# A change to a kernel

A Trainium2 kernel in raw Bass. Each change is traced through the code before it is run; then its result is given, and at the end why.

## The inputs

From the reference program:

~~~python
D_MODEL = 4096
BATCH = 1
SEQ = 256
DEPTH = 2
MIX_WIDTH = D_MODEL
BRANCH = MIX_WIDTH // 4
S5_GROUP = 16
S5_GROUPS = BRANCH // S5_GROUP
S5_STATE = 64
S5_DT_MIN = 1e-3
S5_DT_MAX = 1e-1
MLA_NOPE = 128
MLA_ROPE = 64
MLA_V = 128
MLA_HEADS = BRANCH // MLA_V
MLA_Q_RANK = D_MODEL * 3 // 16
MLA_KV_RANK = D_MODEL // 8
ROPE_THETA = 10000.0
Q_BLOCK = 128
NEG_INF = -1e30
GLA_HEADS = 4
GLA_DV = BRANCH // GLA_HEADS
GLA_DK = GLA_DV // 2
GLA_GATE_RANK = 16
GLA_TAU = 16.0
GLA_CHUNK = 64
LRU_BLOCKS = 8
LRU_BLOCK_W = BRANCH // LRU_BLOCKS
LRU_CONV = 4
LRU_C = 8.0
NORM_EPS = 1e-6
IN_SIZES = (BRANCH, BRANCH,
            MLA_Q_RANK, MLA_KV_RANK, MLA_ROPE, BRANCH,
            GLA_HEADS * GLA_DK, GLA_HEADS * GLA_DK, BRANCH,
            GLA_GATE_RANK, BRANCH,
            BRANCH, BRANCH)
IN_COLS = 7 * BRANCH + MLA_Q_RANK + MLA_KV_RANK + MLA_ROPE + 2 * GLA_HEADS * GLA_DK + GLA_GATE_RANK
kernel_name = "hybrid_s5_mla_gla_rglru_parallel_heads"
~~~

The reference program's inputs, by name, type and shape:

~~~text
x: float32 [1, 256, 4096]
positions: int32 [1, 256]
norm_g: float32 [2, 4096]
w_in: float32 [2, 4096, 9552]
s5_lambda_re: float32 [2, 64, 64]
s5_lambda_im: float32 [2, 64, 64]
s5_b_re: float32 [2, 64, 64, 16]
s5_b_im: float32 [2, 64, 64, 16]
s5_c_re: float32 [2, 64, 16, 64]
s5_c_im: float32 [2, 64, 16, 64]
s5_d: float32 [2, 64, 16]
s5_log_dt: float32 [2, 64]
s5_w_glu: float32 [2, 1024, 1024]
s5_b_glu: float32 [2, 1024]
s5_out_g: float32 [2, 1024]
mla_q_norm_g: float32 [2, 768]
mla_kv_norm_g: float32 [2, 512]
mla_w_uq: float32 [2, 768, 1536]
mla_w_uk: float32 [2, 512, 1024]
mla_w_uv: float32 [2, 512, 1024]
mla_out_g: float32 [2, 1024]
gla_w_gate: float32 [2, 16, 512]
gla_b_gate: float32 [2, 512]
gla_out_g: float32 [2, 1024]
lru_conv_w: float32 [2, 4, 1024]
lru_conv_b: float32 [2, 1024]
lru_w_a: float32 [2, 8, 128, 128]
lru_b_a: float32 [2, 1024]
lru_w_x: float32 [2, 8, 128, 128]
lru_b_x: float32 [2, 1024]
lru_lambda: float32 [2, 1024]
lru_out_g: float32 [2, 1024]
w_out: float32 [2, 4096, 4096]
final_g: float32 [4096]
~~~

## The kernel

This version passes the check below. Parts that the changes do not touch are left out, as marked.

~~~python
import numpy as np
import concourse.bass as bass
from concourse import mybir
from contextlib import ExitStack
P = 128
L = 2
T = 256
D = 4096
KT = D // P
BR = D // 4
G8 = BR // P
QR, KVR, ROPE = D * 3 // 16, D // 8, 64
CQ, CKV = QR // P, KVR // P
CC = 256
CH_HALF = KT // 2
# ... lines 16 to 25 left out
Y_GLU = {3: 0, 5: 1, 6: 2, 7: 3, 9: 4, 10: 5, 13: 6, 14: 7}
Y_OUT = {0: 8, 1: 9, 4: 10, 5: 11, 10: 12, 11: 13, 12: 14, 13: 15}
# ... lines 28 to 41 left out
def trunk(nc, w, x, pos, const, small, pg_in, s5raw, mlaw_d, mixw_d, wg2_d, out):
# ... lines 43 to 45 left out
    with ctx:
# ... lines 47 to 200 left out
        def _(pe):
# ... lines 202 to 240 left out
            with pe.Fori(0, L) as l:
# ... lines 242 to 279 left out
                with pe.Fori(0, G8) as g:
                    it = l * G8 + g
                    n0, h0 = n_l + N_GATE + g * CH_PAIR, h_l + H_GATE + g * 2
                    def s5_in(j):
                        if j == 0:
                            pe.wait_ge(us_ready, it + 1)
                            pe.wait_ge(mix_loaded, it * 16 + 16)
                        pe.wait_ge(bu_read, it * 4 + (j + 1))
                        r = slice(32 * j, 32 * j + 32)
                        mm(ps[:, B_BU, 0:T], mixw[r, 2, :], us[r, :], start=True, stop=True)
                        mm(ps[:, B_BU, T:], mixw[r, 3, :], us[r, :], start=True, stop=True).then_inc(bu_ready, 1)
                    def s5_out(j):
                        if j == 0:
                            pe.wait_ge(cprime_ready, it + 1)
                            pe.wait_ge(iter_done, it + 1)
                        pe.wait_ge(state_ready, it * 4 + (j + 1))
                        o = ps[32 * j:32 * j + 32, B_Y, 0:T]
                        mm(o, cprime[:, 0, j, :], xx[:, 0, :], start=True, stop=False)
                        mm(o, cprime[:, 1, j, :], xx[:, 1, :], start=False, stop=True).then_inc(state_used, 1)
# ... lines 299 to 316 left out
                        for k in range(CKV):
                            mm(ps[:, B_A, 0:T], mlaw[:, P * k:P * k + P], zb[:, Z_CKV + k, :],
                               start=(k == 0), stop=(k == CKV - 1))
                        for b in range(2):
                            for k in range(CKV):
                                last = mm(ps[:, B_A, T + P * b:T + P * b + P], zb[:, Z_CKV + k, P * b:P * b + P],
                                          mlaw[:, KVR + P * k:KVR + P * k + P], start=(k == 0), stop=(k == CKV - 1))
                        last.then_inc(kv_ready, 1)
                    def mla_scores():
                        pe.wait_ge(kv_copied, it + 1)
                        for b in range(2):
                            o = ps[:, B_A, P * b:P * b + P * (b + 1)]
                            mm(o, qn[:, P * b:P * b + P], kv[:, 0, 0:P * (b + 1)], start=True, stop=False)
                            last = mm(o, qr[:, P * b:P * b + P], kext[:, 0:P * (b + 1)], start=False, stop=True)
                        last.then_inc(sc_ready, 1)
                    def mla_turn():
                        pe.wait_ge(probn_ready, it + 1)
                        for b in range(3):
                            last = nc.tensor.transpose(ps[:, B_A, P * b:P * b + P], prob[:, b, :], kc[:, K_ID:K_ID + P])
                        last.then_inc(pt_ready, 1)
                    def mla_out():
                        pe.wait_ge(pt_copied, it + 1)
                        mm(ps[:, B_A, 0:P], kv[:, 1, 0:P], probt[:, 0, :], start=True, stop=True)
                        mm(ps[:, B_A, P:T], kv[:, 1, 0:P], probt[:, 1, :], start=True, stop=False)
                        mm(ps[:, B_A, P:T], kv[:, 1, P:T], probt[:, 2, :], start=False, stop=True).then_inc(o_ready, 1)
                    def gla_gate():
                        pe.wait_ge(wg2_loaded, it * 16 + 16)
                        pe.wait_ge(lru_act, it + 2)
                        mm(ps[:, B_B, 0:T], wg2[64:80, :], kg[64:80, :], start=True, stop=True).then_inc(la_ready, 1)
                    def gla_scores():
                        pe.wait_ge(qk_ready, it + 1)
                        pe.wait_ge(ym_ready, it + 2)
                        for b in range(2):
                            mm(ps[:, B_A, P * b:P * b + P], ki[:, P * b:P * b + P], qd[:, P * b:P * b + P],
                               start=True, stop=True)
                        for b in range(2):
                            last = nc.tensor.transpose(ps[:, B_A, T + P * b:T + P * b + P], ke[:, P * b:P * b + P],
                                                       kc[:, K_ID:K_ID + P])
                        last.then_inc(att_ready, 1)
                    def gla_states():
                        pe.wait_ge(ket_copied, it + 1)
                        pe.wait_ge(cum_ready, it + 1)
                        pe.wait_ge(vs_ready, it + 1)
                        for c in (0, 2, 1):
                            if c == 1:
                                pe.wait_ge(kvs_ready, it * 2 + 1)
                            r = slice(64 * (c % 2), 64 * (c % 2) + 64)
                            last = mm(ps[:, B_B, P * c:P * c + P], probt[r, c // 2, :], vs[r, c // 2, :],
                                      start=True, stop=True)
                            if c:
                                last.then_inc(kvs_ready, 1)
                    def gla_out():
                        pe.wait_ge(att_masked, it + 1)
                        pe.wait_ge(st_ready, it + 2)
                        for b in range(2):
                            mm(ps[:, B_A, P * b:P * b + P], vs[:, b, :], attm[:, b, :], start=True, stop=True)
                            for c in (1,) if b == 0 else (2, 3):
                                r = slice(64 * c, 64 * c + 64)
                                last = mm(ps[:, B_A, r], st[:, c - 1, :], qd[:, r], start=False, stop=True,
                                          skip_group_check=True)
# ... lines 377 to 383 stand in the diff
                        if c % CH_HALF == 0:
                            pe.wait_ge(acc_read, h0 + (c // CH_HALF + 1))
                        chunk(n0, c, c // CH_HALF)
                        for step in steps.get(c, ()):
                            step()
                pe.wait_ge(iter_done, l * G8 + (G8 + 1))
                pe.wait_ge(yg_squared, l * G8 + G8)
                columns([(ssq[:, i, :],) for i in range(6)])
                for c in range(4 * CH_GLU):
                    if c % CH_GLU == 0:
                        pe.wait_ge(acc_read, h_l + (H_GLU + c // CH_GLU + 1))
                    if c < CH_GLU:
                        pe.wait_ge(glu_ready, l * 4 + (c + 1))
                    if c == 2:
                        spread([ps[:, B_BU, 0:T], ps[:, B_BU, T:], ps[:, B_A, 0:T], ps[:, B_A, T:],
                                ps[:, B_B, 0:T], ps[:, B_B, T:]], c_l + 3)
                    chunk(n_l + N_GLU, c, (c // CH_GLU) % 2, k0=24, nk=8)
                for c in range(CH_PAIR):
                    if c % CH_HALF == 0:
                        pe.wait_ge(acc_read, h_l + (H_OUT + c // CH_HALF + 1))
                    if c == 6:
                        pe.wait_ge(glu_squared, l * 4 + 4)
                        columns([(sx,)])
                    if c == 9:
                        spread([ps[:, B_Y, 0:T]], c_l + 4)
                    if c < CH_HALF:
                        pe.wait_ge(h_ready, l * 32 + (16 + c + 1))
                    chunk(n_l + N_OUT, c, c // CH_HALF)
                with pe.Fori(1, 8) as i:
                    n0, h0 = n_l + N_OUT + i * CH_PAIR, h_l + H_OUT + i * 2
                    for c in range(CH_PAIR):
                        if c % CH_HALF == 0:
                            pe.wait_ge(acc_read, h0 + (c // CH_HALF + 1))
                        chunk(n0, c, c // CH_HALF)
            pe.wait_ge(sx_ready, L + 1)
            pe.wait_ge(last_squared, L + 1)
            columns([(sx, ssq[:, 0, :], ssq[:, 1, :])])
            spread([ps[:, B_BU, 0:T]], 4 * L + 1)
        @block.scalar
        def _(act):
            own = Own(act, act_own)
            A = nc.scalar.activation
            EPS1, EPS4, HALF_PI, ONE = cst[:, 0:1], cst[:, 1:2], cst[:, 2:3], cst[:, 3:4]
            def hi(n0, c):
                s, d = (c + LOOK) % RAW, (c + LOOK) % W2
                act.wait_ge(raw_loaded[s], n0 * (16 // RAW) + 16 * ((c + LOOK) // RAW + 1))
                act.wait_ge(chunk_done, n0 + (c + LOOK + 1))
                A(w2[:, d, :, 0, :], raw[:, s, :, :], ACT.Copy).then_inc(hi_ready, 1)
            def evac(h0, half, n_done, tiles=2):
                act.wait_ge(chunk_done, n_done + W2)
                act.wait_ge(acc_read, h0 + 2)
                A(half_lo[:, 0:tiles, :], ps[:, 2 * half:2 * half + tiles, 0:T], ACT.Copy).then_inc(lo_copied, 1)
            def rms(count, cols, n, eps):
                act.wait_ge(cols_ready, count)
                A(ncol[:, 0:cols], ps[:, B_Y, 0:cols], ACT.Sqrt, bias=eps, scale=1.0 / n).then_inc(rms_ready, 1)
            def split_hi(k, count):
                act.wait_ge(hf_ready, count)
                A(hb[:, 2 * k:2 * k + 2, 0, :], hf[k % 3][:, :, :], ACT.Copy).then_inc(h_hi_ready, 1)
            act.dma_start(posi[:, :], pos.partition_broadcast(P)).then_inc(pos_loaded, 16)
            act.dma_start(sm_all[:, :, :], small).then_inc(small_loaded, 16)
            act.wait_ge(consts_made, 1)
            act.wait_ge(rope_made, 1)
            A(gb[0:64, :], ga[0:64, :], ACT.Abs).then_inc(act_prep, 1)
            act.wait_ge(act_prep, 1)
            A(rope[0:64, :], gb[0:64, :], ACT.Sin, bias=HALF_PI[0:64], scale=-1.0).then_inc(act_prep, 1)
            A(rope[64:96, :], ga[64:96, :], ACT.Sin, scale=-1.0).then_inc(act_prep, 1)
            A(rope[96:128, :], ga[96:128, :], ACT.Sin).then_inc(act_prep, 1)
            for i in range(8):
                act.wait_ge(x_loaded[i], 16)
                if i >= 2:
                    act.wait_ge(x_ready, i - 1)
                A(gs5[:, 4 * (i % 2):4 * (i % 2) + 4, :], zb[:, 4 * i:4 * i + 4, :], ACT.Square).then_inc(squares_made, 1)
                if i == 4:
                    act.dma_start(kc[:, :], const).then_inc(const_loaded, 16)
            for s in range(LOOK):
                act.wait_ge(raw_loaded[s], 16)
                act.wait_ge(chunk_done, s + 1)
                A(w2[:, s, :, 0, :], raw[:, s, :, :], ACT.Copy).then_inc(hi_ready, 1)
            act.dma_start(xres, zb[:, 0:KT, :]).then_inc(x_stored, 16)
            act.dma_start(pg_all[:, :, :, :], pg_in).then_inc(small_loaded, 16)
            act.dma_start(s5_all[:, :, :, :], s5raw).then_inc(small_loaded, 16)
            act.dma_start(mlaw[:, :], mlaw_d[0, :, 0:CQ * T]).then_inc(qw_loaded, 16)
            act.dma_start(mixw[:, :, :], mixw_d[0]).then_inc(mix_loaded, 16)
            act.dma_start(wg2[64:80, :], wg2_d[0]).then_inc(wg2_loaded, 16)
            act.sem_inc(yg_ready, 1)
            act.sem_inc(ym_ready, 1)
            act.sem_inc(lru_act, 1)
            act.sem_inc(tab_ready, 1)
            with act.Fori(0, L) as l:
                n_l, h_l, c_l = l * N_LAYER, l * H_LAYER, l * 4
                rms(c_l + 1, 2, D, EPS1)
                for c in range(CH_PAIR):
                    if c < CH_HALF:
                        split_hi(c, l * 32 + (c + 1))
                    hi(n_l, c)
                    if c % CH_HALF == CH_HALF - 1:
                        evac(h_l + c // CH_HALF, c // CH_HALF, n_l + (c + 1))
                with act.Fori(1, 8) as i:
                    n0, h0 = n_l + i * CH_PAIR, h_l + i * 2
                    for c in range(CH_PAIR):
                        hi(n0, c)
                        if c % CH_HALF == CH_HALF - 1:
                            evac(h0 + c // CH_HALF, c // CH_HALF, n0 + (c + 1))
                for c in range(CH_PAIR):
                    hi(n_l + 8 * CH_PAIR, c)
                    if c % CH_HALF == CH_HALF - 1:
                        evac(h_l + (16 + c // CH_HALF), c // CH_HALF, n_l + (8 * CH_PAIR + c + 1), 2 - c // CH_HALF)
                for c in range(2 * CH_PAIR):
                    hi(n_l + N_V, c)
                    if c % CH_HALF == CH_HALF - 1:
                        evac(h_l + (H_V + c // CH_HALF), (c // CH_HALF) % 2, n_l + (N_V + c + 1))
                    if c == 21:
                        act.wait_ge(cols_ready, c_l + 2)
                        A(ncol[:, 0:2], ps[:, B_Y, 0:2], ACT.Sqrt, bias=EPS1, scale=1.0 / QR)
                        A(ncol[:, 2:4], ps[:, B_Y, 2:4], ACT.Sqrt, bias=EPS1, scale=1.0 / KVR).then_inc(rms_ready, 1)
                    if c == 10:
                        act.wait_ge(pgl_dve, 3 * l + 1)
                        A(lru8[:, 1, :], lru8[:, 0, :], ACT.Exp, scale=-1.0).then_inc(pgl_act, 1)
                    if c == 34:
                        act.wait_ge(pgl_dve, 3 * l + 3)
                        A(s5[:, 8, :], s5[:, 7, :], ACT.Sin, scale=TWO_PI)
                        A(s5[:, 9, :], s5[:, 7, :], ACT.Sin, scale=TWO_PI / 2).then_inc(pgl_act, 1)
                with act.Fori(0, G8) as g:
                    it = l * G8 + g
                    n0, h0 = n_l + N_GATE + g * CH_PAIR, h_l + H_GATE + g * 2
                    def silu_set():
                        nc.scalar.preload_act_table_set("silu_and_others")
                    def tables(j):
                        act.wait_ge(nf_ready, it * 4 + (j + 1))
                        act.wait_ge(tab_used, it * 4 + (j + 1))
                        act.wait_ge(back_ready, it * 4 + (j + 1))
                        own.do(A(tau[:, :], nf[:, :], ACT.Abs))
                        own.do(A(tab[:, 1, :], nf[:, :], ACT.Sin, scale=TWO_PI))
                        own.do(A(tab[:, 2, :], nf[:, :], ACT.Sin, scale=-TWO_PI))
                        own.wait()
                        A(tab[:, 0, :], tau[:, :], ACT.Sin, bias=HALF_PI, scale=-TWO_PI).then_inc(tab_ready, 1)
                    def lru_tanh():
                        act.wait_ge(ri_ready, it + 1)
                        act.wait_ge(yl_ready, it + 1)
                        own.do(A(trti[:, 0, :], ps[:, B_B, 0:T], ACT.Tanh, bias=pg[:, C_HBA:C_HBA + 1], scale=0.5))
                        A(trti[:, 1, :], ps[:, B_B, T:], ACT.Tanh, bias=pg[:, C_HBX:C_HBX + 1],
                          scale=0.5).then_inc(lru_act, 1)
                        own.wait()
                        own.do(A(tw[:, :], trti[:, 0, :], ACT.Tanh, bias=pg[:, C_SP2:C_SP2 + 1],
                                 scale=pg[:, C_SP2:C_SP2 + 1]))
                    def lru_root():
                        own.wait()
                        own.do(A(sq[:, :], tw[:, :], ACT.Sqrt))
                    def lru_exp():
                        own.wait()
                        A(decay[:, :], trti[:, 0, :], ACT.Exp, bias=pg[:, C_NSP4:C_NSP4 + 1],
                          scale=pg[:, C_NSP4:C_NSP4 + 1]).then_inc(decays_ready, 1)
                    def mla_q():
                        act.wait_ge(q_ready, it + 1)
                        A(qn[:, :], ps[:, B_A, 0:T], ACT.Copy).then_inc(qn_ready, 1)
                        act.dma_start(mlaw[:, 0:2 * KVR], mlaw_d[it, :, CQ * T:]).then_inc(kvw_loaded, 16)
                    def mla_kv():
                        act.wait_ge(kv_ready, it + 1)
                        A(kv[:, :, :].rearrange("p a t -> p (a t)"), ps[:, B_A, :], ACT.Copy).then_inc(kv_copied, 1)
                        act.dma_start(mlaw[:, :], mlaw_d[it + 1, :, 0:CQ * T]).then_inc(qw_loaded, 16)
                    def mla_exp():
                        act.wait_ge(max_ready, it + 1)
                        own.do(A(prob[:, 0, :], prob[:, 0, :], ACT.Exp, bias=row[:, 2:3], scale=SCALE,
                                 accum_out=row[:, 4:5]))
                        A(prob[:, 1:3, :], prob[:, 1:3, :], ACT.Exp, bias=row[:, 3:4], scale=SCALE,
                          accum_out=row[:, 5:6]).then_inc(prob_ready, 1)
                    def mla_turn():
                        act.wait_ge(pt_ready, it + 1)
                        A(probt[:, :, :].rearrange("p a t -> p (a t)"), ps[:, B_A, 0:3 * P], ACT.Copy).then_inc(pt_copied, 1)
                    def mla_out():
                        act.wait_ge(o_ready, it + 1)
                        act.wait_ge(iter_done, it + 1)
                        A(ym[:, :], ps[:, B_A, 0:T], ACT.Copy).then_inc(ym_ready, 1)
                    def exp_set():
                        nc.scalar.preload_act_table_set("natural_log_exp_and_others")
                    def gla_gate():
                        act.wait_ge(la_ready, it + 1)
                        A(ga[:, :], ps[:, B_B, 0:T], ACT.Abs, bias=pg[:, C_GLAB:C_GLAB + 1]).then_inc(la_abs, 1)
                        act.wait_ge(la_abs, it + 1)
                        own.do(A(gb[:, :], ga[:, :], ACT.Exp, scale=-1.0))
                    def gla_ln():
                        own.wait()
                        A(gb[:, :], gb[:, :], ACT.Ln, bias=ONE).then_inc(la_act, 1)
                    def gla_decays():
                        act.wait_ge(cum_ready, it + 1)
                        own.do(A(ep[:, :], cum[:, :], ACT.Exp, scale=1.0 / TAU))
                        own.do(A(ga[:, :], cum[:, :], ACT.Exp, scale=-1.0 / TAU))
                    def gla_rest():
                        for c in range(4):
                            r = slice(64 * c, 64 * c + 64)
                            last = A(gb[:, r], cum[:, r], ACT.Exp, bias=tot[:, c:c + 1], scale=-1.0 / TAU)
                            if c < 3:
                                own.do(last)
                        last.then_inc(gla_exp, 1)
                    def gla_turn():
                        act.wait_ge(att_ready, it + 1)
                        A(probt[:, 0:2, :].rearrange("p a t -> p (a t)"), ps[:, B_A, T:], ACT.Copy).then_inc(ket_copied, 1)
                    def gla_out():
                        act.wait_ge(og_ready, it + 1)
                        act.wait_ge(iter_done, it + 1)
                        A(yg[:, :], ps[:, B_A, 0:T], ACT.Copy).then_inc(yg_ready, 1)
                    def next_mix():
                        act.wait_ge(bu_ready, it * 4 + 4)
                        act.wait_ge(cprime_ready, it + 1)
                        act.dma_start(mixw[:, :, :], mixw_d[it + 1]).then_inc(mix_loaded, 16)
                        act.dma_start(wg2[64:80, :], wg2_d[it + 1]).then_inc(wg2_loaded, 16)
                    def inputs():
                        act.wait_ge(iter_done, it + 1)
                        act.wait_ge(pg_ready, it + 1)
                        A(us[:, :], zb[:, g + Z_S5, :], ACT.Copy).then_inc(us_ready, 1)
                        A(xc[:, :], zb[:, g, :], ACT.Identity, bias=pg[:, C_CONVB:C_CONVB + 1],
                          scale=pg[:, C_CONV + 3:C_CONV + 4]).then_inc(xc_begun, 1)
                    def first_gates():
                        evac(h0, 0, n0 + CH_HALF)
                    def first_silu():
                        act.wait_ge(acc_read, h0 + 3)
                        A(gate[:, 0, :, :], gate[:, 0, :, :], ACT.Silu).then_inc(silu_ready, 1)
                    silu_set()
# ... lines 602 to 608 stand in the diff
                        hi(n0, c)
                        for step in steps.get(c, ()):
                            step()
                    evac(h0 + 1, 1, n0 + CH_PAIR)
                    act.wait_ge(acc_read, h0 + 4)
                    A(gate[:, 1, 0, :], gate[:, 1, 0, :], ACT.Silu).then_inc(silu_ready, 1)
                    own.do(A(gs5[:, g, :], gate[:, 1, 1, :], ACT.Silu))
                    own.restart()
                act.wait_ge(iter_done, l * G8 + (G8 + 1))
                act.wait_ge(chunk_done, n_l + (N_GLU + W2))
                for q in range(4):
                    z = zb[:, Z_S5 + 2 * q:Z_S5 + 2 * q + 2, :]
                    own.chain(A(z, z, ACT.Gelu_apprx_tanh))
                    A(hb[:, 24 + 2 * q:26 + 2 * q, 0, :], z, ACT.Copy).then_inc(gelu_done, 1)
                act.wait_ge(cols_ready, c_l + 3)
                A(ncol[:, 0:4], ps[:, B_Y, 0:4], ACT.Sqrt, bias=EPS1, scale=1.0 / BR)
                A(ncol[:, 4:12], ps[:, B_Y, 4:12], ACT.Sqrt, bias=EPS1, scale=1.0 / (BR // 4)).then_inc(rms_ready, 1)
                def glu_evac(m):
                    evac(h_l + (H_GLU + m), m % 2, n_l + (N_GLU + CH_GLU * (m + 1)))
                def glu_act(m):
                    act.wait_ge(acc_read, h_l + (H_GLU + m + 3))
                    own.do(A(gate[:, m % 2, 0, :], gate[:, m % 2, 0, :], ACT.Tanh,
                             bias=lru8[:, 5, 2 * m:2 * m + 1], scale=0.5))
                    A(gate[:, m % 2, 1, :], gate[:, m % 2, 1, :], ACT.Tanh,
                      bias=lru8[:, 5, 2 * m + 1:2 * m + 2], scale=0.5).then_inc(glu_tanh, 1)
                def glu_square(m):
                    act.wait_ge(y2_ready, l * 4 + (m + 1))
                    act.wait_ge(cols_ready, c_l + 3)
                    if m >= 2:
                        act.wait_ge(glu_squared, l * 4 + (m - 1))
                    A(ssq[:, 2 * (m % 2):2 * (m % 2) + 2, :], zb[:, Z_S5 + 2 * m:Z_S5 + 2 * m + 2, :],
                      ACT.Square).then_inc(y2_squared, 1)
                for c in range(4 * CH_GLU):
                    hi(n_l + N_GLU, c)
                    if c >= CH_GLU and c % CH_GLU == 0:
                        glu_evac(c // CH_GLU - 1)
                    if c >= CH_GLU and c % CH_GLU == 1:
                        glu_act(c // CH_GLU - 1)
                    if c >= CH_GLU and c % CH_GLU == 3:
                        glu_square(c // CH_GLU - 1)
                    if c in Y_GLU:
                        split_hi(Y_GLU[c], l * 32 + (16 + Y_GLU[c] + 1))
                def old_x(h, k):
                    act.dma_start(gate[:, h, :, :], xres[:, k, :]).then_inc(xold_loaded[h], 16)
                def out_evac(i, h):
                    evac(h_l + H_OUT + (i * 2 + h), h, n_l + N_OUT + (i * CH_PAIR + CH_HALF * (h + 1)))
                def out_store(i, h, more):
                    act.wait_ge(outx, l * 16 + (i * 2 + (h + 1)))
                    act.dma_start(xres[:, bass.ds(i * 4 + 2 * h, 2), :], zb[:, bass.ds(i * 4 + 2 * h, 2), :]).then_inc(x_stored, 16)
                    if more:
                        old_x(h, bass.ds(i * 4 + (4 + 2 * h), 2))
                for c in range(CH_PAIR):
                    hi(n_l + N_OUT, c)
                    if c == 0:
                        glu_evac(3)
                    if c == 1:
                        glu_act(3)
                    if c == 4:
                        act.wait_ge(x_stored, 16 * (16 * l + 1))
                        act.wait_ge(y2_ready, 4 * l + 4)
                        for h in range(2):
                            old_x(h, slice(2 * h, 2 * h + 2))
                    if c == 7:
                        rms(c_l + 4, 2, BR, EPS4)
                    if c in Y_OUT:
                        split_hi(Y_OUT[c], l * 32 + (16 + Y_OUT[c] + 1))
                    if c == 3:
                        glu_square(3)
                    if c == CH_HALF:
                        out_evac(0, 0)
                    if c == CH_HALF + 3:
                        out_store(0, 0, True)
                own.restart()
                def out_pair(i, more):
                    for c in range(CH_PAIR):
                        hi(n_l + N_OUT + i * CH_PAIR, c)
                        if c == 0:
                            out_evac(i - 1, 1)
                        if c == 3:
                            out_store(i - 1, 1, True)
                        if c == CH_HALF:
                            out_evac(i, 0)
                        if c == CH_HALF + 3:
                            out_store(i, 0, more)
                with act.Fori(1, 7) as i:
                    out_pair(i, True)
                out_pair(7, False)
                out_evac(7, 1)
                act.wait_ge(outx, l * 16 + 16)
                A(ssq[:, 0:2, :], zb[:, KT - 2:KT, :], ACT.Square).then_inc(last_squared, 1)
                out_store(7, 1, False)
            rms(4 * L + 1, 2, D, EPS1)
        @block.vector
        def _(dve):
            own = Own(dve, dve_own)
            V = nc.vector
            def lo(n0, c):
                s, d = (c + LOOK) % RAW, (c + LOOK) % W2
                dve.wait_ge(hi_ready, n0 + (c + LOOK + 1))
                V.tensor_tensor(w2[:, d, :, 1, :], raw[:, s, :, :], w2[:, d, :, 0, :].bitcast(F),
                                ALU.subtract).then_inc(w2_ready, 1)
            def evac(h0, half, dst, tiles=2):
                dve.wait_ge(lo_copied, h0 + 1)
                V.tensor_tensor(dst, half_lo[:, 0:tiles, :], ps[:, 2 * half:2 * half + tiles, T:],
                                ALU.add).then_inc(acc_read, 1)
            def reciprocals(count, cols):
                dve.wait_ge(rms_ready, count)
                V.reciprocal(rcol[:, 0:cols], ncol[:, 0:cols]).then_inc(rcol_ready, 1)
            def h_mul(c, n):
                if c >= 3:
                    dve.wait_ge(h_ready, n + (c - 2))
                for q in range(2):
                    k = 2 * c + q
                    last = V.scalar_tensor_tensor(out=hf[c % 3][:, q, :], in0=zb[:, k, :], scalar=sm[:, k:k + 1],
                                                  in1=ps[:, B_BU, 0:T], op0=ALU.mult, op1=ALU.mult)
                last.then_inc(hf_ready, 1)
            def y_mul(k, n):
                if k >= 3:
                    dve.wait_ge(h_ready, n + (k - 2))
                if k < 4:
                    src, r = zb[:, 2 * k:2 * k + 2, :], ps[:, B_BU, 0:T]
                elif k < 8:
                    q = k - 4
                    src = vb[:, 2 * q:2 * q + 2, :, :].rearrange("p g t d -> p g (t d)")
                    r = ps[:, B_A + q // 2, T * (q % 2):T * (q % 2) + T]
                elif k < 12:
                    src, r = ymla[:, 2 * k - 16:2 * k - 14, :], ps[:, B_BU, T:]
                else:
                    src, r = gs5[:, 2 * k - 24:2 * k - 22, :], ps[:, B_Y, 0:T]
                V.tensor_tensor(hf[k % 3][:, :, :], src, r.unsqueeze(1).to_broadcast([P, 2, T]),
# ... lines 739 to 774 left out
            with dve.Fori(0, L) as l:
# ... lines 776 to 810 left out
                    own.chain(V.tensor_tensor(p, p, t, ALU.mult))
                def square_up(dst, n, times):
                    p = rows(dst, n)
                    for _ in range(times):
                        own.chain(V.scalar_tensor_tensor(out=p, in0=p, scalar=2.0, in1=p, op0=ALU.add, op1=ALU.mult))
                def s5_relu():
                    own.do(V.tensor_scalar(rows(3), rows(0), 0.0, None, ALU.max))
                    own.chain(V.tensor_scalar(rows(4), rows(0), -1.0, 0.0, ALU.mult, ALU.max))
                    expm1_small(10, 3, 12, 2)
                def s5_dt():
                    own.chain(V.tensor_scalar(rows(10, 2), rows(10, 2), 1.0, None, ALU.add))
                    own.chain(V.reciprocal(rows(11), rows(11)))
                    own.chain(V.tensor_tensor(rows(3), rows(10), rows(11), ALU.mult))
                    own.chain(V.tensor_tensor(rows(4), rows(1), rows(3), ALU.mult))
                def s5_turns():
                    own.chain(V.tensor_tensor(rows(6), rows(2), rows(3), ALU.mult))
                    own.chain(V.tensor_scalar(rows(6), rows(6), 1.0 / (2 * np.pi), None, ALU.mult))
                    own.chain(V.tensor_scalar(rows(7), rows(6), MAGIC, None, ALU.add))
                    own.chain(V.tensor_scalar(rows(7), rows(7), -MAGIC, None, ALU.add))
                    V.tensor_tensor(rows(7), rows(6), rows(7), ALU.subtract).then_inc(pgl_dve, 1)
                def pcol(c):
                    return pgl[:, :, c:c + 4]
                def s5_scale():
                    dve.wait_ge(pgl_act, 2 * l + 2)
                    own.do(V.tensor_scalar(rows(10), rows(5), 1.0, None, ALU.add))
                    own.chain(V.tensor_tensor(rows(11), rows(9), rows(9), ALU.mult))
                    own.chain(V.scalar_tensor_tensor(out=rows(11), in0=rows(11), scalar=-2.0, in1=rows(10),
                                                     op0=ALU.mult, op1=ALU.mult))
                    own.chain(V.tensor_tensor(rows(11), rows(11), rows(5), ALU.add))
                    own.chain(V.tensor_tensor(rows(12), rows(10), rows(8), ALU.mult))
                    own.chain(V.tensor_tensor(rows(13), rows(1), rows(1), ALU.mult))
                    own.chain(V.tensor_tensor(rows(14), rows(2), rows(2), ALU.mult))
                    own.chain(V.tensor_tensor(rows(13), rows(13), rows(14), ALU.add))
                    own.chain(V.reciprocal(rows(13), rows(13)))
                def s5_scale2():
                    own.do(V.tensor_tensor(rows(14), rows(11), rows(1), ALU.mult))
                    own.do(V.tensor_tensor(rows(15), rows(12), rows(2), ALU.mult))
                    own.do(V.tensor_tensor(rows(16), rows(11), rows(2), ALU.mult))
                    own.chain(V.tensor_tensor(rows(17), rows(12), rows(1), ALU.mult))
                    own.do(V.tensor_tensor(rows(14), rows(14), rows(15), ALU.add))
                    own.chain(V.tensor_tensor(rows(16), rows(16), rows(17), ALU.subtract))
                    view = lambda a: s5[:, a, :].rearrange("p (g j) -> p g j", j=4)
                    own.do(V.tensor_tensor(pcol(C_SR), view(14), view(13), ALU.mult))
                    own.do(V.tensor_tensor(pcol(C_NSI), view(16), view(13), ALU.mult))
                    own.do(V.tensor_copy(pcol(C_R), view(10)))
                    V.tensor_copy(pcol(C_F0), view(7)).then_inc(dve_prep, 1)
                def k_rotate():
                    dve.wait_ge(act_prep, 4)
                    dve.wait_ge(kperm_ready, l + 1)
                    V.tensor_tensor(qr[:, :], ps[:, B_A, 0:T], rope[:, :], ALU.mult).then_inc(krot_ready, 1)
                def k_keep():
                    dve.wait_ge(ksum_ready, l + 1)
                    V.tensor_copy(kext[:, :], ps[:, B_A, 0:T]).then_inc(kext_ready, 1)
                def latent(k):
                    if k == 0:
                        dve.wait_ge(rstd_ready, c_l + 2)
                    r = ps[:, B_B, 0:T] if k < CQ else ps[:, B_B, T:]
                    V.scalar_tensor_tensor(out=zb[:, Z_CQ + k, :], in0=zb[:, Z_CQ + k, :],
                                           scalar=sm[:, S_QG + k:S_QG + k + 1], in1=r, op0=ALU.mult,
                                           op1=ALU.mult).then_inc(latents_ready, 1)
                own.chain(V.tensor_copy(sm[:, :], sm_all[:, l, :]))
                reciprocals(c_l + 1, 2)
                dve.wait_ge(rstd_ready, c_l + 1)
                h_mul(0, l * 32)
                for c in range(CH_PAIR):
                    if c < CH_HALF - 1:
                        h_mul(c + 1, l * 32)
                    lo(n_l, c)
                    if c == CH_HALF - 1:
                        dve.wait_ge(x_stored, 16 * (16 * l + 1))
                    if c % CH_HALF == CH_HALF - 1:
                        h = c // CH_HALF
                        evac(h_l + h, h, zb[:, 2 * h:2 * h + 2, :])
                own.restart()
                with dve.Fori(1, 8) as i:
                    for c in range(CH_PAIR):
                        lo(n_l + i * CH_PAIR, c)
                        if c % CH_HALF == CH_HALF - 1:
                            h = c // CH_HALF
                            evac(h_l + (i * 2 + h), h, zb[:, bass.ds(i * 4 + 2 * h, 2), :])
                for c in range(CH_PAIR):
                    lo(n_l + 8 * CH_PAIR, c)
                    if c == CH_HALF - 1:
                        evac(h_l + 16, 0, zb[:, KT:KT + 2, :])
                    if c == CH_PAIR - 1:
                        evac(h_l + 17, 1, kg[:, :].unsqueeze(1), 1)
                steps = {4: [k_rotate], 7: [k_keep], 9: [lru_abs], 11: [lru_softplus], 13: [s5_relu],
                         16: [lambda: square_up(10, 2, 5)], 18: [lambda: square_up(10, 2, 5)], 20: [s5_dt],
                         22: [lambda: reciprocals(c_l + 2, 4)], 24: [lambda: expm1_small(5, 4, 12, 1)],
                         26: [lambda: square_up(5, 1, 5)], 28: [lambda: square_up(5, 1, 5)], 30: [s5_turns],
                         36: [s5_scale], 38: [s5_scale2]}
                for k in range(CQ + CKV):
                    steps[40 + 2 * k] = [lambda k=k: latent(k)]
                for c in range(2 * CH_PAIR):
                    lo(n_l + N_V, c)
                    for step in steps.get(c, ()):
                        step()
                    if c % CH_HALF == CH_HALF - 1:
                        h = c // CH_HALF
                        evac(h_l + (H_V + h), h % 2, vb[:, 2 * h:2 * h + 2, :, :].rearrange("p g t d -> p t g d"))
                own.restart()
                with dve.Fori(0, G8) as g:
                    it = l * G8 + g
                    n0, h0 = n_l + N_GATE + g * CH_PAIR, h_l + H_GATE + g * 2
                    def s5_rotate(j):
                        dve.wait_ge(bu_ready, it * 4 + (j + 1))
                        dve.wait_ge(tab_ready, it * 4 + (j + 2))
                        dve.wait_ge(state_used, it * 4 + (j + 1))
                        own.do(V.tensor_tensor(xx[:, :, :], bu, tab[:, 0:1, :].to_broadcast([P, 2, T]), ALU.mult))
                    def s5_rotate2(j):
                        V.tensor_tensor(yy[:, :, :], bu[:, ::-1, :], tab[:, 2:0:-1, :], ALU.mult).then_inc(bu_read, 1)
                    def s5_sum(j):
                        own.wait()
                        dve.wait_ge(bu_read, it * 4 + (j + 2))
                        own.do(V.tensor_tensor(xx[:, :, :], xx[:, :, :], yy[:, :, :], ALU.add))
                    def s5_scan(j):
                        own.wait()
                        for a in range(2):
                            V.tensor_tensor_scan(g2[:, a, :], pg[:, C_R + j:C_R + j + 1].to_broadcast([P, T]),
                                                 xx[:, a, :], 0.0, ALU.mult, ALU.add).then_inc(scanned, 1)
                    def s5_back(j):
                        dve.wait_ge(scanned, it * 8 + (2 * j + 2))
                        V.tensor_tensor(yy[:, :, :], g2[:, ::-1, :], tab[:, 1:3, :], ALU.mult).then_inc(tab_used, 1)
                    def s5_state(j):
                        dve.wait_ge(tab_used, it * 4 + (j + 2))
                        dve.wait_ge(back_ready, it * 4 + (j + 2))
                        V.tensor_tensor(xx[:, :, :], xx[:, :, :], yy[:, :, :], ALU.add).then_inc(state_ready, 1)
                    def conv(d):
                        if d == 1:
                            dve.wait_ge(xc_begun, it + 1)
                        else:
# ... lines 942 to 1021 left out
                    def first_gates():
# ... lines 1023 to 1033 left out
                    steps = {0: [lambda: conv(1), lambda: conv(2)], 1: [lambda: conv(3)], 3: [q_rotate],
                             9: [row_max], 12: [lru_in, gla_log], 13: [gla_cum], 14: [prob_norm], 15: [lru_in2],
                             16: [lru_scan], 18: [gla_qk], 17: [first_gates], 19: [gla_k], 24: [gla_mask],
# ... lines 1037 to 1073 left out
                for c in range(4 * CH_GLU):
# ... lines 1075 to 1080 left out
                    if c in Y_GLU:
                        y_mul(Y_GLU[c], l * 32 + 16)
# ... lines 1083 to 1092 left out
                for c in range(CH_PAIR):
# ... lines 1094 to 1105 left out
                    if c in Y_OUT:
                        y_mul(Y_OUT[c], l * 32 + 16)
# ... lines 1108 to 1129 left out
        def _(pool):
# ... lines 1131 to 1154 left out
            with pool.Fori(0, L) as l:
# ... lines 1156 to 1235 left out
                for c in range(4 * CH_GLU):
                    if c in Y_GLU:
                        split_lo(Y_GLU[c], l * 32 + (16 + Y_GLU[c] + 1))
                    if c >= CH_GLU and c % CH_GLU == 3:
                        add_pair(c // CH_GLU - 1)
                for c in range(CH_HALF):
                    if c in Y_OUT:
                        split_lo(Y_OUT[c], l * 32 + (16 + Y_OUT[c] + 1))
# ... lines 1244 to 1360 left out
~~~

## The check

Each version is built for the chip and then run in the instruction-level simulator with its race detector on. The run must end, and the outputs must be finite and agree with the reference within bounds. A version can fail by a data race, a semaphore race, a deadlock, NaN or inf, wrong values, a read of memory that it has not written, or a refusal by the build. The simulator fills memory that was never written with NaN and refuses most reads of bytes that still belong to an earlier tile. The race detector takes semaphore waits and drains, with what follows from them, as order. Queue order serves between TensorE's matmuls and transposes, except in the row-tile case below; on another engine it does not order a compute instruction's write after an earlier compute instruction's read, whatever the distance. It also counts as data races, when nothing orders them, two engines on one PSUM bank and 32-partition quadrant, reads included; two matmuls from different row tiles of one tiling mode into one bank and quadrant; and two Pool instructions in which different Q7 cores both read or both write the same 16 partitions, the cores being counted from each operand's start partition. A wait on an engine's compute instruction covers its earlier compute instructions. Most reads of SBUF or PSUM bytes last written under another tensor's name are refused, padding included.

## Change 1, to the kernel above

~~~diff
--- before.py
+++ after.py
@@ -377,7 +377,7 @@
                         last.then_inc(og_ready, 1)
                     steps = {0: [mla_q], 1: [lambda: s5_in(0)], 3: [lru_gates], 5: [mla_kv],
                              6: [lambda: s5_in(1)], 7: [mla_scores], 8: [gla_gate], 10: [lambda: s5_out(0)],
-                             14: [lambda: s5_in(2)], 16: [mla_turn], 17: [lambda: s5_out(1)], 19: [mla_out],
+                             14: [lambda: s5_in(2)], 17: [mla_turn], 18: [lambda: s5_out(1)], 20: [mla_out],
                              21: [lambda: s5_in(3)], 22: [gla_scores], 25: [gla_states, lambda: s5_out(2)],
                              29: [gla_out], 31: [lambda: s5_out(3)]}
                     for c in range(CH_PAIR):
@@ -602,7 +602,7 @@
                     steps = {0: [inputs], 1: [lambda: tables(0)], 2: [mla_q], 4: [lru_tanh], 6: [mla_kv],
                              8: [lambda: tables(1)], 9: [lru_root], 10: [exp_set, gla_gate], 11: [lru_exp, gla_ln],
                              12: [mla_exp],
-                             14: [gla_decays], 15: [gla_rest], 16: [silu_set, lambda: tables(2)], 18: [mla_turn],
+                             14: [gla_decays], 15: [gla_rest], 16: [silu_set, lambda: tables(2)], 19: [mla_turn],
                              17: [first_gates], 19: [first_silu], 21: [mla_out], 23: [lambda: tables(3)], 24: [gla_turn],
                              26: [next_mix], 30: [gla_out]}
                     for c in range(CH_PAIR):
~~~

### Trace

1. The diff, hunk by hunk.
 - Hunk 1, TensorE `steps`: `mla_turn` moves from 16 to 17, `s5_out(1)` from 17 to 18, `mla_out` from 19 to 20. It touches PSUM bank `B_A`, bank `B_Y` partitions 32 to 63, and `pt_ready`, `pt_copied`, `o_ready`, `state_used`.
 - Hunk 2, ScalarE `steps`: `16: [...], 18: [mla_turn]` becomes `16: [...], 19: [mla_turn]`. The next line, unchanged, holds `17: [first_gates], 19: [first_silu]`. It touches `probt`, `B_A`, `pt_ready`, `pt_copied`.

2. Hunk 1, keys. The TensorE dict now has 0, 1, 3, 5, 6, 7, 8, 10, 14, 17, 18, 20, 21, 22, 25, 29, 31. All are distinct, so every step survives. Relative order stays `s5_in(2)`, `mla_turn`, `s5_out(1)`, `mla_out`, `s5_in(3)`, `gla_scores`. Only the number of `chunk` calls between them changes.

3. Hunk 1, bank `B_A`. Could the later transposes meet another user of the bank? `mla_turn` on TensorE starts with `pe.wait_ge(probn_ready, it + 1)`, and `mla_out` starts with `pe.wait_ge(pt_copied, it + 1)`. `gla_scores` at 22 still follows, with `pe.wait_ge(ym_ready, it + 2)`. The waits travel inside the functions, so moving the calls loses none.

4. Hunk 1, `s5_out(1)`. It waits `state_ready` for `it * 4 + 2` and writes `B_Y` partitions 32 to 63. Vector needs its `state_used` increment in `s5_rotate(2)`, through `state_used >= it * 4 + 3`. The key of that Vector step is left out, so how close the one-chunk delay comes to a cycle there cannot be read.

5. Hunk 2, keys. The ScalarE dict in source order: 0, 1, 2, 4, 6, 8, 9, 10, 11, 12, 14, 15, 16, 19 (`mla_turn`), 17, 19 (`first_silu`), 21, 23, 24, 26, 30. Key 19 occurs twice. What does a Python dict display keep? The later value replaces the earlier one with no error, so `steps[19]` is `[first_silu]`. In the former text `mla_turn` had key 18 to itself.

6. Consequence in the loop. `for step in steps.get(c, ()): step()` reaches c = 18 with nothing and c = 19 with `first_silu` only. ScalarE's `mla_turn` is never called, so neither its wait on `pt_ready` nor `A(probt[...], ps[:, B_A, 0:3 * P], ACT.Copy).then_inc(pt_copied, 1)` is emitted in any trip.

7. Does something else raise `pt_copied`? Among the printed lines that copy is its only increment. The starting `act.sem_inc` calls cover `yg_ready`, `ym_ready`, `lru_act`, `tab_ready`, and not `pt_copied`. Its one printed waiter is TensorE's `mla_out`.

8. First trip, l = 0, g = 0, it = 0. TensorE runs `mla_turn` at c = 17, raises `pt_ready` to 1, runs `s5_out(1)` at 18, then at c = 20 issues `pe.wait_ge(pt_copied, 1)`. The semaphore is at 0 and stays there. `o_ready` is not raised, nor are chunks 21 to 31 issued.

9. The others. ScalarE at c = 21 would run `act.wait_ge(o_ready, 1)` in `mla_out`; before that its `hi(n0, c)` may already stop on `chunk_done`, which needs chunk c + LOOK. Either way it stops. Vector's `lo` waits `hi_ready` and stops behind it. No printed path lets TensorE go on. A middle trip (it = 5) and the last (it = 15) are never reached.

10. Could a fault come before the stop? `probt` is read by TensorE `mla_out` only behind the failed wait, so stale or NaN bytes are never consumed. `gla_scores`, which rewrites `B_A`, and `gla_turn`, which rewrites `probt`, lie beyond it. Up to c = 20 the remaining accesses keep their waits, as step 3 found for `B_A`. For the build, the dropped call leaves no illegal operand, and a missing increment is not an operand rule.

11. Weighing. The duplicate key 19 removes the only increment of `pt_copied`; the stop in trip 0 is certain on every schedule and comes ahead of `mla_out`'s use of `probt`. The delayed `s5_out(1)` of step 4 is only a possibility, and would also be a stall. The forecast is a deadlock, with TensorE held at `pt_copied >= 1`.

Verdict before the run: it deadlocks (chance of passing: 2 in 100).

### Result

The version deadlocked.

~~~text
DeadlockException: Deadlock detected!
simulate(): machine quiescent with 20 timeline(s) still parked — deadlock:
  The program has branches, so an instruction said to be still to come may never run.
  Core 0: PE is stuck at I-2349 (Matmult, kernel.py:339): pt_copied (Sem183) is 0 and must be >= 1. Nothing found on this core adds to it.
  Core 0: DVE is stuck at I-7198 (TensorTensor, kernel.py:708): hi_ready (Sem127) is 377 and must be >= 378. ACT I-3617 (Activation, kernel.py:431) adds 1 on each pass of its loop, and ACT is stuck in that loop at I-4860; 303 more instructions would add to it.
  Core 0: ACT is stuck at I-4860 (EventSemaphore, just before kernel.py:556): o_ready (Sem184) is 0 and must be >= 1. PE I-2351 (Matmult, kernel.py:341) would add 1, but comes 2 instructions after I-2349, where PE is stuck.
  Core 0:
~~~

## Trying a fix

Step 5 found it: key 19 stands twice in ScalarE's `steps`. PE at I-2349 is the `pt_copied >= 1` wait, with "Nothing found" adding; ACT at I-4860 (`o_ready`) and DVE at I-7198 (`hi_ready` 377) follow. Both functions must share key 19.

~~~diff
--- before.py
+++ after.py
@@ -603,6 +603,6 @@
                              8: [lambda: tables(1)], 9: [lru_root], 10: [exp_set, gla_gate], 11: [lru_exp, gla_ln],
                              12: [mla_exp],
-                             14: [gla_decays], 15: [gla_rest], 16: [silu_set, lambda: tables(2)], 19: [mla_turn],
-                             17: [first_gates], 19: [first_silu], 21: [mla_out], 23: [lambda: tables(3)], 24: [gla_turn],
+                             14: [gla_decays], 15: [gla_rest], 16: [silu_set, lambda: tables(2)],
+                             17: [first_gates], 19: [mla_turn, first_silu], 21: [mla_out], 23: [lambda: tables(3)], 24: [gla_turn],
                              26: [next_mix], 30: [gla_out]}
                     for c in range(CH_PAIR):
~~~

`mla_turn` is called again at 19, before `first_silu`, so `pt_copied` rises once a trip, and ScalarE still reaches it before its `mla_out` at 21. TensorE raises `pt_ready` at 17 and needs the copy at 20. The new risk is a cycle through `s5_out(1)` at 18, but the failed run passed that step, with Vector already waiting on the `hi_ready` count after ScalarE's 377. A race against a left-out line is a small remainder. Chance of passing: 93 in 100.

The patched version passed the check.

The pass confirms that `pt_copied` rises again and that the moved steps, with `s5_out(1)` at 18, close no cycle; the patched version was not run on a chip. The patch cures the fault, adds no wait, and keeps every move of the change. "Both functions must share key 19" is too strong: keys 18 and 20 were free in that dict, so `first_silu` could have taken either, though this run tested neither.

## Why change 1 failed

A Python dict display with a repeated key keeps the later value and raises no error, so the earlier step leaves the program with its wait and its increment. The rule comes from the language and from the loop over `steps.get(c, ())`. Before the change, key 18 belonged to `mla_turn` alone.

On a chip, not run, the same wait could not be met; the Trainium skill's page on debugging hangs lists an unsatisfiable semaphore wait as a cause of hangs.

The trace in hindsight. The forecast was right. Step 5 decided it by listing the ScalarE keys, and steps 6 to 8 followed the lost increment to its waiter. One aside in step 9 is false: `hi(n0, c)` does not need chunk c + LOOK. `evac` waits for `n_done + W2`, so `chunk_done` runs W2 ahead of the finished chunks and `hi` needs only chunk c + LOOK - W2; ScalarE did pass `hi` at c = 21. The forecast does not rest on it. Step 9 left open where ScalarE stops, at `o_ready` or earlier on `chunk_done`; the message settles it as `o_ready`. Step 7 spoke only for printed lines, and the message closes that too, since it found nothing on the core that adds to the semaphore. Step 4's doubt about the delayed `s5_out(1)` rested on a left-out Vector key; the patched version keeps that step at 18 and passed, so the delay closes no cycle.

To carry over. When an entry in a dict of scheduled steps gets a new key, check every line of that dict for the same key: a repeated key silently drops the earlier step together with its waits and increments.
